# A change to a kernel

A Trainium2 kernel in Tile for eight cores. Each change is traced through the code before it is run; then its result is given, and at the end why.

## The inputs

From the reference program:

~~~python
D_MODEL = 1024
BATCH = 1
SEQ = 128
DEPTH = 2
DEC_BATCH = 1
DEC_SEQ = 256
PAST_LEN = 128
GRID_W = 64
N_HEADS = 8
N_KV_HEADS = 2
HEAD_DIM = 64
ATTN_W = N_HEADS * HEAD_DIM
KV_W = N_KV_HEADS * HEAD_DIM
POOL_WINDOWS = (2, 4, 8, 16)
POOL_GROUPS = len(POOL_WINDOWS)
POOL_GROUP_W = 128
POOL_W = POOL_GROUPS * POOL_GROUP_W
A_IN_W = ATTN_W + 2 * KV_W + POOL_W
MIX_W = ATTN_W + POOL_W
CONV_W = D_MODEL
CONV_K = 3
PEER_HEADS = 8
PEER_NKEYS = 128
PEER_EXPERTS = PEER_NKEYS * PEER_NKEYS
PEER_TOPK = 16
PEER_DK = 128
PEER_BLOCK = 128
Q_BLOCK = 128
ROPE_THETA = 10000.0
N_ATTN_LAYERS = (DEPTH + 1) // 2
N_CONV_LAYERS = DEPTH // 2
EPS = 1e-6
kernel_name = "hybrid_diffusion_attn_pool_conv_peer_step"
_drawn_inputs = setup_float32
def setup_float32(seed: int = 0) -> dict:
    key = jax.random.key(0)
    ks = jax.random.split(key, 24)
    def nrm(k, shape, s):
        return jax.random.normal(k, shape, jnp.float32) * s
    D = D_MODEL
    return {
        "x_prompt": nrm(ks[0], (BATCH, SEQ, D), 1.0),
        "x_sample": nrm(ks[1], (DEC_BATCH, DEC_SEQ, D), 1.0),
        "cache_k": nrm(ks[2], (DEC_BATCH, N_ATTN_LAYERS, PAST_LEN, N_KV_HEADS, HEAD_DIM), 1.0),
        "cache_v": nrm(ks[3], (DEC_BATCH, N_ATTN_LAYERS, PAST_LEN, N_KV_HEADS, HEAD_DIM), 1.0),
        "c": nrm(ks[4], (DEC_BATCH, D), 1.0),
        "c_ctx": nrm(ks[5], (D,), 1.0),
        "mod_w": nrm(ks[6], (DEPTH, D, 6 * D), 0.5 * D ** -0.5),
        "mod_b": nrm(ks[7], (DEPTH, 6 * D), 0.02),
        "norm1_g": 1.0 + nrm(ks[8], (DEPTH, D), 0.02),
        "norm2_g": 1.0 + nrm(ks[9], (DEPTH, D), 0.02),
        "a_in_w": nrm(ks[10], (N_ATTN_LAYERS, D, A_IN_W), D ** -0.5),
        "a_out_w": nrm(ks[11], (N_ATTN_LAYERS, MIX_W, D), MIX_W ** -0.5),
        "q_norm_g": 1.0 + nrm(ks[12], (N_ATTN_LAYERS, HEAD_DIM), 0.02),
        "k_norm_g": 1.0 + nrm(ks[13], (N_ATTN_LAYERS, HEAD_DIM), 0.02),
        "pool_w": nrm(ks[14], (N_ATTN_LAYERS, POOL_GROUPS, POOL_GROUP_W, POOL_GROUP_W), POOL_GROUP_W ** -0.5),
        "pool_scale": 0.5 + nrm(ks[15], (N_ATTN_LAYERS, POOL_W), 0.1),
        "c_in_w": nrm(ks[16], (N_CONV_LAYERS, D, 3 * CONV_W), D ** -0.5),
        "c_conv_w": nrm(ks[17], (N_CONV_LAYERS, CONV_K, CONV_W), CONV_K ** -0.5),
        "c_out_w": nrm(ks[18], (N_CONV_LAYERS, CONV_W, D), CONV_W ** -0.5),
        "peer_wq": nrm(ks[19], (DEPTH, D, PEER_HEADS * 2 * PEER_DK), D ** -0.5),
        "peer_subkeys": nrm(ks[20], (DEPTH, 2, PEER_NKEYS, PEER_DK), PEER_DK ** -0.5),
        "peer_u": nrm(ks[21], (DEPTH, PEER_EXPERTS, D), D ** -0.5),
        "peer_v": nrm(ks[22], (DEPTH, PEER_EXPERTS, D), 0.5),
        "final_g": 1.0 + nrm(ks[23], (D,), 0.02),
    }
def setup_float32(seed=0):
    import zlib
    import numpy as np
    out = dict(_drawn_inputs(seed))
    spreads = {}
    factors = {'cache_k': 3.857,
     'cache_v': 3.38,
     'norm1_g': 2.959,
     'norm2_g': 3.024,
     'q_norm_g': 8.0,
     'k_norm_g': 2.819,
     'final_g': 2.918}
    for name, (base, spread) in spreads.items():
        noise = np.random.default_rng([zlib.crc32(name.encode()), seed]).standard_normal(out[name].shape)
        drawn = base * np.exp(spread * noise) if base else spread * noise
        out[name] = __import__('jax').numpy.asarray(drawn.astype(out[name].dtype))
    for name, factor in factors.items():
        out[name] = (out[name] * factor).astype(out[name].dtype)
    return out
def setup_inputs():
    return {k: jnp.asarray(v).astype(jnp.bfloat16) for k, v in setup_float32(0).items()}
~~~

## The kernel

This version passes the check below. Parts that the changes do not touch are left out, as marked.

~~~python
import numpy as np
from concourse import mybir, bass
BF = mybir.dt.bfloat16
F32 = mybir.dt.float32
F16 = mybir.dt.float16
I32 = mybir.dt.int32
OP = mybir.AluOpType
AF = mybir.ActivationFunctionType
AX = mybir.AxisListType
SH = ("core_a", "core_b", "hbm")
GROUPS = [list(range(8))]
EPS = 1e-6
# ... lines 13 to 54 left out
    for g, win in enumerate((2, 4, 8, 16)):
# ... lines 56 to 63 left out
def _body(tc, ins, outs):
    nc = tc.nc
    V, S, P, T = nc.vector, nc.scalar, nc.gpsimd, nc.tensor
    pid = nc.partition_id()
    rope_c = nc.inline_tensor(_rope_tables(), "rope_tab")
    band_c = nc.inline_tensor(_bands(), "band_tab")
    NT = (16, 32)
    NA = (128, 256)
    A, B = 0, 1
# ... lines 73 to 81 left out
    def next_phase(outs_, n):
        if phase[0] is not None:
            phase[0].close()
        phase[0] = Phase(outs_, n) if n else None
    def exch(out, in_, **kw):
        sem = phase[0].sems.pop(0)
        inc = phase[0].cc.remote_dma_broadcast_einops(out, in_, remote_sem=sem, **kw)
        phase[0].cc.wait_inc(sem, inc, acquire=[out])
    def gate(dma, on):
        tc.add_manual_dep(dma.ins, on.ins.name,
                          mybir.DependencyInfo(mybir.DependencyClass.Sync, mybir.DependencyReason.DATA))
# ... lines 93 to 97 left out
    with tc.sbuf_pool(name="sb", bufs=1) as sb, \
# ... lines 99 to 101 left out
        def pt(shape, dt, tag, name):
            return ps.tile(shape, dt, tag=tag, name=name, bufs=banks[tag])
        one_a = sb.tile([128, 1], F32, name="one_a")
        V.memset(one_a[:], 0.0)
        warm = sb.tile([128, 1], F32, name="warm")
        crow = sb.tile([16, 128], BF, name="crow")
        nc.sync.dma_start(out=crow[0:8, :], in_=ins["c_ctx"].rearrange("(k p) -> k p", p=128))
        S.dma_start(out=crow[8:16, :], in_=ins["c"][0].rearrange("(k p) -> k p", p=128))
        S.activation(warm[:], one_a[:], AF.Exp)
        vrow = sb.tile([128, 128], BF, name="vrow")
        V.memset(vrow[:], 0.0)
        r0 = 0
# ... lines 114 to 120 stand in the diff
            n = len(t.shape)
            if n == 2:
                return t[:]
            names = " ".join("abcdef"[:n - 1])
            return t[:].rearrange(f"p {names} -> p ({names})")
        ma = {l: sb.tile([128, 8, 12], F32, name=f"ma{l}") for l in range(2)}
        mixr, halls, hks = {}, {}, {}
        def rx_mix(l):
# ... lines 129 to 138 stand in the diff
        next_phase([flat(ma[0])] + rx_mix(0) + rx_hall(0, 1) + rx_hk(0, B), 6)
# ... lines 140 to 150 stand in the diff
            r = []
            for c in range(3):
                mw = uvt(f"modw{l}_{c}")[:].rearrange("p (k c) -> p k c", k=8)
                nc.sync.dma_start(out=mw, in_=ins["mod_w"][l].rearrange("(k p) c -> p k c", p=128)[
                    :, :, c * 256:c * 256 + 256])
                r.append(mw)
            return r
        for t in (1, 2):
# ... lines 159 to 177 stand in the diff
        T.transpose(cp_[:], crow[:], ident[0:16, 0:16])
        cvec = sb.tile([128, 16], F32, name="cvec")
        V.tensor_copy(cvec[:], cp_[:])
        sg = sb.tile([128, 16], F32, name="sg")
        S.activation(sg[:], cvec[:], AF.Exp, scale=-1.0)
        V.tensor_scalar(sg[:], sg[:], 1.0, None, OP.add)
        V.reciprocal(sg[:], sg[:])
# ... lines 185 to 197 stand in the diff
            V.tensor_scalar(v[:], in_, n * EPS, None, OP.add)
            S.activation(v[:], v[:], AF.Sqrt)
            V.reciprocal(out, v[:])
        mods, late = {}, {}
        def modulation_mm(l, modw, mp, ms):
            for m in ms:
                for k in range(8):
                    T.matmul(mp[:, m, :], lhsT=modw[m // 2][:, k, (m % 2) * 128:(m % 2) * 128 + 128], rhs=sc[:, k, :],
                             start=(k == 0), stop=(k == 7))
        def modulation_x(l, mp):
            mine = sb.tile([128, 6, 2], F32, name=f"mine{l}")
            late["mine"] = V.tensor_tensor(mine[:], mp[:],
                            vcol("mod_b", 6 * l, 6 * l + 6).unsqueeze(2).to_broadcast([128, 6, 2]), OP.add)
            exch(ma[l][:], mine[:].rearrange("p m s -> p (m s)"), repeat="R p f -> S p R f")
        def modulation(l, modw):
            mp = pt([128, 6, 2], F32, "sc", f"mp{l}")
            modulation_mm(l, modw, mp, range(6))
            modulation_x(l, mp)
        def modulation_b(l):
            mv = ma[l][:].rearrange("p r (m s) -> p (r m) s", s=2).rearrange("p (t k) s -> p t k s", k=8)
            sca = sb.tile([128, 2, 8, 2], F32, name=f"sca{l}")
            for n, key in ((0, "n1"), (1, "n2")):
                i = V.scalar_tensor_tensor(sca[:, n], mv[:, 3 * n + 1], 1.0,
                                       vcol(key, 8 * l, 8 * l + 8).unsqueeze(2).to_broadcast([128, 8, 2]),
                                       OP.add, OP.mult)
            mods[l] = (mv, sca)
            return i
        def mvec(l, t, s):
            mv, sca = mods[l]
            src = sca[:, t // 3] if t % 3 == 1 else mv[:, t]
            return src[:, :, s:s + 1].to_broadcast([128, 8, NT[s]])
        preload(AF.Sqrt)
        ss = m0.tile([128, 3], F32, name="ss")
        rst = m0.tile([128, 3], F32, name="rst")
        xs = xt[:].bitcast(F16)
        win = m0.tile([128, 8, 320], BF, name="win")
# ... lines 234 to 244 stand in the diff
                hp = pt([128, 2, 384], F16, ("tr", "tr", "sc", "g")[k // 2], f"hp{k}")
            hps.append(hp[:, k % 2, :])
        mp0 = pt([128, 6, 2], F32, "sc", "mp0")
        for i, t in enumerate((1, 2, 0)):
            junk = m0.tile([128, 1024], BF, name="junk", tag="junk", bufs=2)
            S.activation(junk[:], xt[:, t, :], AF.Square, accum_out=ss[:, t:t + 1])
            rsq(rst[:, t:t + 1], ss[:, t:t + 1], 1024)
            V.tensor_scalar(xs[:, t, :], xt[:, t, :], rst[:, t:t + 1], None, OP.mult)
# ... lines 253 to 263 stand in the diff
        band = m0.tile([128, 640], F16, name="band")
        nc.sync.dma_start(out=band[:], in_=band_c[bass.ds(pid // 2, 1)].rearrange("a p f -> (a p) f"))
        poolw = m0.tile([128, 64], BF, name="poolw")
        nc.sync.dma_start(out=poolw[:], in_=ins["pool_w"][0, 0])
        pscb = m0.tile([128, 1], BF, name="pscb")
        nc.sync.dma_start(out=pscb[64:128, :], in_=ins["pool_scale"].rearrange("a p -> p a"))
        xo = m0.tile([48, 1024], BF, name="xo")
        nc.sync.dma_start(out=xo[0:16, :], in_=ins["x_prompt"][0, bass.ds(pid * 16, 16), :])
        nc.sync.dma_start(out=xo[16:48, :], in_=ins["x_sample"][0, bass.ds(pid * 32, 32), :])
        late["m0"] = modulation_b(0)
        gp = pt([128, 128], F32, "sc", "gp")
        T.matmul(gp[:], lhsT=ones[0:1, :], rhs=grow[:], start=True, stop=True)
        gain = m0.tile([128, 2, 64], F32, name="gain")
        gc = m0.tile([128, 2, 2, 64], F32, name="gc")
        gs = m0.tile([128, 2, 2, 64], F32, name="gs")
        def gains():
            V.tensor_copy(gain[:, 0, :], gp[:, 0:64])
            V.tensor_scalar(gain[:, 1, :], gp[:, 64:128], 8.0, None, OP.mult)
            for t in range(2):
                P.tensor_tensor(gc[:, t], gain[:], rope[:, t, 0:1, :].to_broadcast([128, 2, 64]), OP.mult)
                for a in range(2):
                    g4 = gain[:, a].rearrange("p (s h f) -> p s h f", s=2, h=2)
                    o4 = gs[:, t, a].rearrange("p (s h f) -> p s h f", s=2, h=2)
                    r4 = rope[:, t, 1].rearrange("p (s h f) -> p s h f", s=2, h=2)
# ... lines 288 to 297 left out
        zps = {t: pt([128, 320], F32, "mm", f"zp{t}") for t in (1, 2, 0)}
# ... lines 299 to 305 left out
        for ts in ((1, 2), (0,)):
# ... lines 307 to 312 left out
        for o, cols in ((0, bass.ds(576 - kv * 64, 64)), (64, bass.ds(704 - kv * 64, 64))):
# ... lines 314 to 316 left out
        vh = m0.tile([128, 4, 64], F16, name="vh")
# ... lines 318 to 324 left out
        def u_units(l, engs):
            uts, uns = [], {}
            def load(c, on=None):
                un = sb.tile([128, 2, 1024], BF, name=f"un{l}_{c}", tag="un", bufs=3)
# ... lines 329 to 332 left out
            def unit(c, j, eng):
                if j == 0:
                    uts.append(uvt(f"ut{l}_{c}")[:].rearrange("p (j k e) -> p j k e", j=2, k=8))
                un, ut = uns[c], uts[c]
# ... lines 337 to 354 left out
        def scorew_units(l, wq, sk, eng):
            skT = sb.tile([128, 2, 128], BF, name=f"skT{l}", tag="skT")
            wqT = uvt(f"wqT{l}")[:].rearrange("p (a k e) -> p a k e", a=2, k=8)
            ws = sb.tile([128, 8, 256], F16, name=f"ws{l}", tag="ws")
            def copy(o, i):
                if eng == "V":
                    V.tensor_copy(o, i)
                else:
                    S.copy(o, i)
# ... lines 364 to 373 left out
            def wsu(k):
                wsp = pt([128, 2, 2, 128], F32, "tr", "wsp")
# ... lines 376 to 378 left out
                copy(ws[:, k:k + 2, :], wsp[:].rearrange("p j a e -> p j (a e)"))
            return [skt, lambda: wqt(0), lambda: wqt(1)] + [(lambda k=k: wsu(k)) for k in range(0, 8, 2)], ws
        def load_v(l, c, vts, on):
            vt = uvt(f"vt{l}_{c}")[:].rearrange("p (j d) -> p j d", j=2)
            gate(nc.sync.dma_start(out=vt, in_=ins["peer_v"][l, c * 256:c * 256 + 256].rearrange(
                "(j p) d -> p j d", p=128)), on)
# ... lines 385 to 391 stand in the diff
        uload(2)
        wo0 = sb.tile([128, 8, 1024], BF, name="wo0", tag="wo")
        for h in range(2):
            gate(nc.sync.dma_start(out=wo0[64 * h:64 * h + 64],
                                   in_=ins["a_out_w"][0, 512 * h:512 * h + 512].rearrange("(r p) d -> p r d", p=64)),
                 mod0_done)
        modw1 = []
        def load_modw1(c):
            mw = uvt(f"modw1_{c}")[:].rearrange("p (k c) -> p k c", k=8)
            gate(nc.sync.dma_start(out=mw, in_=ins["mod_w"][1].rearrange("(k p) c -> p k c", p=128)[
# ... lines 402 to 408 left out
        vts0, vts1 = [], []
        for_u0 = iter(uu0)
        def fill(it, n=1):
            for _ in range(n):
                f = next(it, None)
                if f:
                    f()
        sqs = m0.tile([128, 6, 64], F32, name="sqs")
        s7 = m0.tile([128, 6], F32, name="s7")
        r7 = m0.tile([128, 6], F32, name="r7")
        qk = m0.tile([128, 3, 2, 64], F32, name="qk")
        qh = m0.tile([128, 3, 2, 64], F16, name="qh")
# ... lines 421 to 442 stand in the diff
        for h in range(2):
            V.tensor_tensor(o6[:, :, h], q6[:, :, 1 - h], g6[:, :, h], OP.mult)
        V.tensor_tensor(qh[:, 1:3], t1[:], t2[:], OP.add)
        qT = m0.tile([64, 384], F16, name="qT")
        kT = m0.tile([64, 512], F16, name="kT")
        qkb = pt([64, 640], F16, "sc", "qkb")
        T.transpose(qkb[:, 512:640], ckh[:], identh[:])
        for t in (1, 2):
            T.transpose(qkb[:, t * 128 - 128:t * 128], qh[:, t, 0, :], identh[:])
# ... lines 452 to 457 stand in the diff
        qka = pt([64, 256], F16, "sc", "qka")
        mx = m0.tile([128, 3], F32, name="mx")
        zs = m0.tile([128, 3], F32, name="zs")
        pr = m0.tile([128, 3, 384], F16, name="pr")
        pT = m0.tile([128, 896], F16, name="pT")
        sps = {}
        def scores(t):
            ks, n = (0, 128) if t == 0 else (128, 384)
            sps[t] = sp = pt([128, 512], F32, "mm", "sp")
# ... lines 467 to 487 left out
        dp = pt([128, 384], F32, "g", "dp")
        T.matmul(dp[:, 0:128], lhsT=ph[:, 0, :], rhs=band[:, 0:128], start=True, stop=True)
        for kt in range(2):
            T.matmul(dp[:, 128:384], lhsT=ph[:, 1 + kt, :], rhs=band[:, 128 + kt * 256:384 + kt * 256],
# ... lines 492 to 504 stand in the diff
        S.activation(mixs[B][64:128], yp[64:128, 128:384].rearrange("p (s t) -> p s t", s=8), AF.Copy,
                     scale=psc[64:128, :])
        soft2(0)
        opb = pt([128, 256], F32, "mm", "opb")
        for kt in range(3):
            T.matmul(opb[0:64, :], lhsT=vh[:, 1 + kt, :], rhs=pT[:, 128 + kt * 256:384 + kt * 256],
                     start=(kt == 0), stop=(kt == 2))
        V.tensor_copy(mixs[B][0:64], opb[0:64, :].rearrange("p (s t) -> p s t", s=8))
        def mix_exch(s, m):
            exch(mixr[s][:], m[:], rearrange="R p S f -> S p R f")
# ... lines 515 to 525 left out
        xp_ = pt([128, 8, 48], BF, "sc", "xp_")
        for k in range(8):
            T.transpose(xp_[:, k, :], xo[:, k * 128:k * 128 + 128], ident[0:48, 0:48])
        x = {}
        off = (0, 16)
        def xtile(s, name):
            return sb.tile([128, 8, NT[s]], F32, name=f"x{name}{s}", tag=f"x{s}", bufs=2)
# ... lines 533 to 545 stand in the diff
            oys[s] = yp = pt([128, 8, NT[s]], F32, "g" if s == A else "sc", f"oy{s}")
            for d in range(8):
# ... lines 548 to 560 stand in the diff
            v = wk.tile([128, w], F32, name="rnv", tag=f"rnv{w}", bufs=1)
            y = wk.tile([128, w], F32, name="rny", tag=f"rny{w}", bufs=1)
            a = wk.tile([128, w], F32, name="rna", tag=f"rna{w}", bufs=1)
            V.tensor_scalar(v[:], in_, n * EPS, None, OP.add)
# ... lines 565 to 573 stand in the diff
            for k in range(8):
                T.matmul(np_[:], lhsT=ones[:], rhs=q[:, k, :], start=(k == 0), stop=(k == 7))
            r = wk.tile([128, n], F32, name="nr", tag=f"nr{s}")
            if newton:
                rsq_newton(r[:], np_[:], 1024, n)
# ... lines 579 to 592 stand in the diff
            hall[s] = halls[l, n, s]
            exch(hall[s][:], hs[:], repeat="R p k t -> S p k R t")
        rt = {}
        def score_mm(s, ws):
            rt[s] = []
            for t in range(NA[s] // 128):
                sp = pt([128, 256], F32, "sc", "rsp")
                for k in range(8):
# ... lines 601 to 610 stand in the diff
                                       iota[:], OP.bitwise_and, OP.bitwise_or)
                sv = wk.tile([128, 2, 16], F32, name="sv", tag="sv")
                se2 = wk.tile([128, 2, 128], F32, name="se2", tag="se2")
                for a in range(2):
                    V.max(sv[:, a, 0:8], se[:, a, :])
                for a in range(2):
# ... lines 617 to 622 stand in the diff
                V.tensor_scalar(ix[:, 1, :], sv[:, 1, :].bitcast(I32), 127, None, OP.bitwise_and)
                cd = wk.tile([128, 70], F32, name="cd", tag="cd")
                pay = wk.tile([128, 70], I32, name="pay", tag="pay")
                for src, dst, op in ((sv, cd, OP.add), (ix, pay, OP.bitwise_or)):
                    for a0, na, nb, o in ((0, 2, 16, 0), (2, 6, 5, 32), (8, 8, 1, 62)):
                        V.tensor_tensor(dst[:, o:o + na * nb].rearrange("p (a b) -> p a b", a=na),
                                        src[:, 0, a0:a0 + na].unsqueeze(2).to_broadcast([128, na, nb]),
                                        src[:, 1, 0:nb].unsqueeze(1).to_broadcast([128, na, nb]), op)
                ct = wk.tile([128, 70], F32, name="ct", tag="ct")
                V.tensor_scalar(ct[:], cd[:], cd[:, 0:1], -VAL_RANGE, OP.subtract, OP.max)
                ki = wk.tile([128, 70], I32, name="ki", tag="ki")
                V.tensor_scalar(ki[:], ct[:], VAL_RANGE, VAL_ONE * 2 ** VAL_BITS, OP.add, OP.mult)
                kf = wk.tile([128, 70], F32, name="kf", tag="kf")
                V.scalar_tensor_tensor(kf[:].bitcast(I32), ki[:], -(2 ** VAL_BITS), pay[:], OP.bitwise_and,
                                       OP.bitwise_or)
                kf2 = wk.tile([128, 70], F32, name="kf2", tag="kf2")
# ... lines 639 to 648 stand in the diff
            V.tensor_scalar(qv[:], ki16, VAL_BITS, None, OP.logical_shift_right)
            e = wk.tile([128, nt, 16], F32, name="e", tag=f"e{s}", bufs=1)
            th = wk.tile([128, nt, 16], F32, name="th", tag=f"th{s}", bufs=1)
            S.activation(th[:], qv[:], AF.Tanh, scale=0.5 / VAL_ONE, bias=nrange[:])
            V.tensor_scalar(dec[:, 0], ki16, 7, 127, OP.logical_shift_right, OP.bitwise_and)
            V.tensor_scalar(dec[:, 1], ki16, 127, None, OP.bitwise_and)
            tt = wk.tile([128, nt, 3, 16], F16, name="tt", tag=f"tt{s}", bufs=1)
            V.tensor_copy(tt[:, :, 0:2, :].rearrange("p t j k -> p j t k"), dec[:])
            V.tensor_scalar(e[:], th[:], -1.0, 1.0, OP.mult, OP.add)
            V.reciprocal(e[:], e[:])
            V.scalar_tensor_tensor(e[:], th[:], 1.0, e[:], OP.add, OP.mult)
            z = wk.tile([128, nt], F32, name="z", tag=f"z{s}", bufs=1)
            V.tensor_reduce(z[:], e[:], AX.X, OP.add)
            V.reciprocal(z[:], z[:])
            V.tensor_tensor(tt[:, :, 2, :], e[:], z[:].unsqueeze(2).to_broadcast([128, nt, 16]), OP.mult)
            rt[s] = tt
        def hk_exch(s, l):
            nt = NA[s] // 128
            tp = pt([48, NA[s]], F16, "tr", "tp")
            for t in range(nt):
                T.transpose(tp[:, t * 128:t * 128 + 128], rt[s][:, t].rearrange("p j k -> p (j k)"), identh[:])
            ts = wk.tile([48, NA[s]], F16, name="ts", tag=f"ts{s}", bufs=1)
            V.tensor_copy(ts[:], tp[:])
            exch(hks[s][:], ts[:], rearrange="R (j k) (S t) -> S (R k) j t", sizes=dict(k=16))
        oab = {}
        def onehot(s, c):
            oa = pp.tile([128, 128, 16], F16, name="oa", tag="oa", bufs=2)
            ob = pp.tile([128, 128, 16], F16, name="ob", tag="ob", bufs=2)
            def bc(j):
                return hks[s][:, j, c * 16:c * 16 + 16].unsqueeze(1).to_broadcast([128, 128, 16])
            V.tensor_tensor(ob[:], ramp[:], bc(1), OP.is_equal)
            V.tensor_tensor(oa[:], ramp[:], bc(0), OP.is_equal)
            V.tensor_tensor(oa[:], oa[:], bc(2), OP.mult)
            oab[s, c] = (oa, ob)
        gsds = {}
        def gate_mm(s, c, n4):
# ... lines 685 to 688 left out
            gp = pt([128, 4, 128], F32, "g", "gp")
# ... lines 690 to 693 left out
        def rx_gr(l):
            for s, c in ((B, 0), (B, 1), (A, 0)):
                grs[s, c] = pp.tile([128, 8, 16, 16], F16, name=f"gr{l}{s}{c}", tag="gr", bufs=3)
            return [flat(grs[k]) for k in ((B, 0), (B, 1), (A, 0))]
        def rx_y(l, s):
            yrs[s] = [sb.tile([128, 8, CD[s], NT[s]], F16, name=f"yr{l}{s}", tag=f"yr{s}", bufs=8 // CD[s])
                      for _ in range(8 // CD[s])]
            return [flat(t) for t in yrs[s]]
# ... lines 702 to 715 left out
        def wmul(s, c):
            sl = slice(c * 16, c * 16 + 16)
            for j in range(0, 16, 8):
                a = acts[s][:, j:j + 8, :, sl].rearrange("p j r n -> p r j n")
                V.tensor_tensor(a, a, grs[s, c][:, :, j:j + 8, :], OP.mult)
        yrs = {}
        CD = (4, 2)
        def v_step(s, vts, l):
            cur = {}
            cd = CD[s]
            def step(d):
# ... lines 727 to 730 left out
                vp = pt([128, NA[s]], F32, "mm", "vpp")
# ... lines 732 to 740 left out
        def ysum_mm(s, cs):
            if cs[0] == 0:
                yrs[s, "p"] = pt([128, 8, NT[s]], F32, "sc", f"ysum{s}")
            ysum = yrs[s, "p"]
            cd = CD[s]
            for c in cs:
                for r in range(8):
                    T.matmul(ysum[:, cd * c:cd * c + cd, :], lhsT=identh[:], rhs=yrs[s][c][:, r], start=(r == 0),
                             stop=(r == 7))
        def ysum_x(s, l):
            gated_add(s, l, 5, yrs[s, "p"][:], f"v{l}")
        nq = {}
# ... lines 753 to 764 left out
        S.copy(vo[:, 0, :], vh[:, 0, :])
        S.copy(ok[:], zpo[:, 0:64])
        S.activation(oks[:], zpo[:, 0:64], AF.Square, accum_out=so[:])
        outproj_x(B, 0)
        P.tensor_tensor(ko[:, 0, :], qk[:, 0, 1, :], gain[:, 1, :], OP.mult)
        rsq(so[:], so[:], 64)
        V.scalar_tensor_tensor(ko[:, 1, :], ok[:], so[:], gain[:, 1, :], OP.mult, OP.mult)
        outproj_mm(A, wo0, 0)
        norm_gather(B, 0, 1, *nq[B])
        outproj_x(A, 0)
        sw0[3]()
# ... lines 776 to 786 stand in the diff
        flush()
        load_cin(1)
        nc.sync.dma_start(out=outs[2][0, 0], in_=ko[:])
        nc.sync.dma_start(out=outs[3][0, 0], in_=vo[:])
        m0p.__exit__(None, None, None)
        ppp = tc.sbuf_pool(name="pp", bufs=1, reuse_waits="tile")
        pp = ppp.__enter__()
        wo1 = sb.tile([128, 8, 1024], BF, name="wo1", tag="wo")
        def load_wo1(q):
            gate(nc.sync.dma_start(out=wo1[:, 2 * q:2 * q + 2, :], in_=ins["c_out_w"][0].rearrange(
                "(r p) d -> p r d", p=128)[:, 2 * q:2 * q + 2, :]), last["i"])
        def gq(s, c, a, b):
            def f():
                for n4 in range(a, b):
                    gate_mm(s, c, n4)
                if b == 4:
                    gate_ex(s, c)
            return f
        def join(*ds):
            r = {}
            for d in ds:
                for i, f in d.items():
                    r.setdefault(i, []).extend(f)
            return r
# ... lines 811 to 832 stand in the diff
                    4: [gq(A, 0, 3, 4)], 6: [lambda: wmul(A, 0)]}
        def load_wq1():
            late["wq"] = scorew_load(1, last["i"])
        uu1, uts1, uload = u_units(1, "VSSVSVSVSSSSSSSS")
        uload1 = uload
        peer_u(0, uts0, ws0, vts0, for_u0, ({}, {
            2: [lambda: load_cin(2)], 8: [lambda: load_modw1(0)], 13: [lambda: load_modw1(1)],
        }))
        for_u1 = iter(uu1)
        late["sw"] = []
        def load_wq1b():
            load_wq1()
            sw, late["ws1"] = scorew_units(1, *late["wq"], "V")
            late["sw"] += sw
        def sw1():
            late["sw"].pop(0)()
        run(8, v_step(B, vts0, 0), join(a_gates(), {
            0: [lambda: load_modw1(2), load_wq1b],
# ... lines 851 to 862 stand in the diff
            3: [lambda: norm_gather(B, 1, 0, *nq[B])],
        })
        cps = {}
        def conv_mm(s):
            cps[s] = []
            for j in (1, 2, 0):
                cp = pt([128, NA[s]], F32, "mm", f"cp{j}")
# ... lines 870 to 873 left out
        def conv_rest(s):
# ... lines 875 to 881 left out
            V.tensor_scalar(cy[:], ups[:, 0:n], vcol("cw", 0, 1), None, OP.mult)
            V.scalar_tensor_tensor(cy[:], ups[:, 1:n + 1], vcol("cw", 1, 2), cy[:], OP.mult, OP.add)
            V.scalar_tensor_tensor(cy[:], ups[:, 2:n + 2], vcol("cw", 2, 3), cy[:], OP.mult, OP.add)
            mixc = sb.tile([128, 8, NT[s]], F16, name=f"mixc{s}", tag=f"mixs{s}")
            V.tensor_tensor(mixc[:], cps[s][2][:].rearrange("p (r t) -> p r t", r=8),
                            cy[:].rearrange("p (r t) -> p r t", r=8), OP.mult)
            mix_exch(s, mixc)
        conv_mm(B)
        conv_rest(B)
        ysum_mm(A, (0, 1))
        ysum_x(A, 0)
# ... lines 893 to 943 stand in the diff
~~~

## The check

Each version is built for the chip and then run in the instruction-level simulator with its race detector on. The run must end, and the outputs must be finite and agree with the reference within bounds. A version can fail by a data race, a semaphore race, a deadlock, NaN or inf, wrong values, a read of memory that it has not written, or a refusal by the build. The simulator fills memory that was never written with NaN and refuses most reads of bytes that still belong to an earlier tile. Tile gives a tile its slot at its first write; tiles of one tag take their slots in the order in which the code first writes them, while other ready work may be reordered; a deadlock over slots is found when the kernel is built. The race detector takes semaphore waits and drains, with what follows from them, as order. Queue order serves between TensorE's matmuls and transposes, except in the row-tile case below; on another engine it does not order a compute instruction's write after an earlier compute instruction's read, whatever the distance. It also counts as data races, when nothing orders them, two engines on one PSUM bank and 32-partition quadrant, reads included; two matmuls from different row tiles of one tiling mode into one bank and quadrant; and two Pool instructions in which different Q7 cores both read or both write the same 16 partitions, the cores being counted from each operand's start partition. A wait on an engine's compute instruction covers its earlier compute instructions. Most reads of SBUF or PSUM bytes last written under another tensor's name are refused, padding included.

## Change 1, to the kernel above

~~~diff
--- before.py
+++ after.py
@@ -114,7 +114,7 @@
         rows = {}
         def addrows(key, ap, n):
             nonlocal r0
-            S.dma_start(out=vrow[r0:r0 + n, :], in_=ap)
+            P.dma_start(out=vrow[r0:r0 + n, :], in_=ap)
             rows[key] = r0
             r0 += n
         def flat(t):
@@ -129,10 +129,10 @@
             for s in (B, A):
                 mixr[s] = sb.tile([128, 8, NT[s]], F16, name=f"mixr{l}{s}", tag=f"mixr{s}")
             return [flat(mixr[s]) for s in (B, A)]
-        def rx_hall(l, n):
-            for s in (B, A):
+        def rx_hall(l, n, ss=(B, A)):
+            for s in ss:
                 halls[l, n, s] = sb.tile([128, 8, 8, NT[s]], F16, name=f"hall{l}{n}{s}", tag=f"hall{n}{s}")
-            return [flat(halls[l, n, s]) for s in (B, A)]
+            return [flat(halls[l, n, s]) for s in ss]
         def rx_hk(l, s):
             hks[s] = sb.tile([128, 3, NT[s]], F16, name=f"hk{l}{s}", tag=f"hk{s}")
             return [flat(hks[s])]
@@ -140,11 +140,6 @@
         m0p = tc.sbuf_pool(name="m0", bufs=1)
         m0 = m0p.__enter__()
         xt = m0.tile([128, 3, 1024], BF, name="xt")
-        addrows("mod_b", ins["mod_b"].rearrange("l (m p) -> (l m) p", p=128), 12)
-        addrows("n1", ins["norm1_g"].rearrange("l (k p) -> (l k) p", p=128), 16)
-        addrows("n2", ins["norm2_g"].rearrange("l (k p) -> (l k) p", p=128), 16)
-        addrows("fg", ins["final_g"].rearrange("(k p) -> k p", p=128), 8)
-        addrows("cw", ins["c_conv_w"][0], 3)
         def uvt(name):
             return sb.tile([128, 2048], BF, name=name, tag="uv", bufs=16)
         def load_modw(l):
@@ -159,19 +154,28 @@
             nc.sync.dma_start(out=xt[:, t, :], in_=ins["x_sample"][0, t * 128 - 128:t * 128, :])
         nc.sync.dma_start(out=xt[:, 0, :], in_=ins["x_prompt"][0])
         modw0 = load_modw(0)
-        grow = m0.tile([1, 128], BF, name="grow")
-        S.dma_start(out=grow[:, 0:64], in_=ins["q_norm_g"][:, :])
-        S.dma_start(out=grow[:, 64:128], in_=ins["k_norm_g"][:, :])
         ident = sb.tile([128, 128], BF, name="ident")
         V.memset(ident[:], 0.0)
         P.affine_select(ident[:], ident[:], pattern=[[-1, 128]], compare_op=OP.not_equal, fill=1.0, base=0,
                         channel_multiplier=1)
+        addrows("mod_b", ins["mod_b"].rearrange("l (m p) -> (l m) p", p=128), 12)
+        addrows("n1", ins["norm1_g"].rearrange("l (k p) -> (l k) p", p=128), 16)
+        addrows("n2", ins["norm2_g"].rearrange("l (k p) -> (l k) p", p=128), 16)
+        addrows("fg", ins["final_g"].rearrange("(k p) -> k p", p=128), 8)
+        addrows("cw", ins["c_conv_w"][0], 3)
+        grow = m0.tile([1, 128], BF, name="grow")
+        P.dma_start(out=grow[:, 0:64], in_=ins["q_norm_g"][:, :])
+        P.dma_start(out=grow[:, 64:128], in_=ins["k_norm_g"][:, :])
         identh = sb.tile([128, 128], F16, name="identh")
         V.tensor_copy(identh[:], ident[:])
         ones = sb.tile([128, 128], BF, name="ones")
         V.memset(ones[:], 1.0)
         nrange = sb.tile([128, 1], F32, name="nrange")
         V.memset(nrange[:], -VAL_RANGE / 2)
+        def keep_warm(n):
+            wz = pt([128, 128], F32, "mm", "wz")
+            for _ in range(n):
+                T.matmul(wz[:], lhsT=ones[:], rhs=ones[:], start=True, stop=True)
         def preload(func):
             S.activation(warm[:], one_a[:], func)
         cp_ = pt([128, 16], BF, "tr", "cp_")
@@ -185,13 +189,9 @@
         sc = sb.tile([128, 8, 2], F16, name="sc")
         V.tensor_tensor(sc[:].rearrange("p k s -> p s k"), cvec[:].rearrange("p (s k) -> p s k", s=2),
                         sg[:].rearrange("p (s k) -> p s k", s=2), OP.mult)
-        vp = pt([128, 128], BF, "tr", "vp")
-        T.transpose(vp[:], vrow[:], ident[:])
         vec = sb.tile([128, 128], F32, name="vec")
-        V.tensor_copy(vec[:], vp[:])
         def vcol(key, a, b):
             return vec[:, rows[key] + a:rows[key] + b]
-        V.tensor_scalar(vec[:, rows["n1"]:rows["fg"] + 8], vec[:, rows["n1"]:rows["fg"] + 8], 32.0, None, OP.mult)
         def rsq(out, in_, n):
             w = in_.shape[-1]
             v = wk.tile([128, w], F32, name="rsv", tag=f"rsv{w}")
@@ -234,11 +234,11 @@
         wino = m0.tile([128, 8, 128], BF, name="wino")
         aw = ins["a_in_w"][0].rearrange("(k p) c -> p k c", p=128)
         kv = pid // 4
-        for o, cols in ((0, bass.ds(pid * 64, 64)), (64, bass.ds(kv * 64 + 512, 64))):
+        for o, cols in ((0, bass.ds(pid * 64, 64)), (64, bass.ds(kv * 64 + 512, 64)),
+                        (128, bass.ds(kv * 64 + 640, 64))):
             nc.sync.dma_start(out=win[:, :, o:o + 64], in_=aw[:, :, cols])
-        wz = pt([128, 128], F32, "mm", "wz")
-        for _ in range(16):
-            T.matmul(wz[:], lhsT=ones[:], rhs=ones[:], start=True, stop=True)
+        nc.sync.dma_start(out=win[:, :, 192:320], in_=aw[:, :, bass.ds(pid // 2 * 128 + 768, 128)])
+        keep_warm(16)
         hps = []
         for k in range(8):
             if k % 2 == 0:
@@ -253,11 +253,14 @@
             for k in range(8):
                 T.transpose(hps[k][:, t * 128:t * 128 + 128], xs[:, t, k * 128:k * 128 + 128], identh[:])
             modulation_mm(0, modw0, mp0, (2 * i, 2 * i + 1))
+        vp = pt([128, 128], BF, "sc", "vp")
+        T.transpose(vp[:], vrow[:], ident[:])
+        V.tensor_copy(vec[:], vp[:])
+        V.tensor_scalar(vec[:, rows["n1"]:rows["fg"] + 8], vec[:, rows["n1"]:rows["fg"] + 8], 32.0, None, OP.mult)
         modulation_x(0, mp0)
-        gate(nc.sync.dma_start(out=win[:, :, 128:192], in_=aw[:, :, bass.ds(kv * 64 + 640, 64)]), late["mine"])
-        nc.sync.dma_start(out=win[:, :, 192:320], in_=aw[:, :, bass.ds(pid // 2 * 128 + 768, 128)])
+        keep_warm(16)
         rope = m0.tile([128, 2, 2, 64], F32, name="rope")
-        nc.sync.dma_start(out=rope[:], in_=rope_c[:])
+        gate(nc.sync.dma_start(out=rope[:], in_=rope_c[:]), late["mine"])
         ckv = m0.tile([128, 2, 64], BF, name="ckv")
         nc.sync.dma_start(out=ckv[:, 0, :], in_=ins["cache_k"][0, 0, :, 0, :])
         nc.sync.dma_start(out=ckv[:, 1, :], in_=ins["cache_v"][0, 0, :, 0, :])
@@ -385,7 +388,7 @@
             vts += [vt[:, 0], vt[:, 1]]
         wq0, sk0 = scorew_load(0, mod0_done)
         sw0, ws0 = scorew_units(0, wq0, sk0, "S")
-        uu0, uts0, uload = u_units(0, "S")
+        uu0, uts0, uload = u_units(0, "SV" + "S" * 14)
         last = {"i": mod0_done}
         uload(0)
         uload(1)
@@ -421,22 +424,22 @@
         ph = m0.tile([128, 3, 128], F16, name="ph")
         t1 = m0.tile([128, 2, 2, 64], F32, name="t1")
         t2 = m0.tile([128, 2, 2, 64], F32, name="t2")
-        for t in (1, 2, 0):
-            S.activation(sqs[:, 2 * t:2 * t + 2].rearrange("p a d -> p (a d)"), zps[t][:, 0:128], AF.Square)
-        V.tensor_reduce(s7[:], sqs[:], AX.X, OP.add)
+        def sq(ts, a, b):
+            for t in ts:
+                S.activation(sqs[:, 2 * t:2 * t + 2].rearrange("p a d -> p (a d)"), zps[t][:, 0:128], AF.Square)
+            V.tensor_reduce(s7[:, a:b], sqs[:, a:b], AX.X, OP.add)
+            rsq(r7[:, a:b], s7[:, a:b], 64)
+        sq((1, 2), 2, 6)
         sw0[0]()
-        rsq(r7[:], s7[:], 64)
-        sw0[1]()
         def qn(t):
             V.tensor_tensor(qk[:, t], zps[t][:, 0:128].rearrange("p (a d) -> p a d", a=2),
                             r7[:, 2 * t:2 * t + 2].unsqueeze(2).to_broadcast([128, 2, 64]), OP.mult)
         qn(1)
         qn(2)
+        sq((0,), 0, 2)
         preload(AF.Exp)
-        for t in (1, 2, 0):
-            S.copy(ph[:, t, :], zps[t][:, 192:320])
-            S.copy(vh[:, t, :], zps[t][:, 128:192])
-        V.tensor_tensor(t1[:], qk[:, 1:3], gc[:], OP.mult)
+        sw0[1]()
+        P.tensor_tensor(t1[:], qk[:, 1:3], gc[:], OP.mult)
         q6 = qk[:, 1:3].rearrange("p t a (s h f) -> p (t a s) h f", s=2, h=2)
         g6 = gs[:].rearrange("p t a (s h f) -> p (t a s) h f", s=2, h=2)
         o6 = t2[:].rearrange("p t a (s h f) -> p (t a s) h f", s=2, h=2)
@@ -452,6 +455,9 @@
             T.transpose(qkb[:, t * 128 + 128:t * 128 + 256], qh[:, t, 1, :], identh[:])
         V.tensor_copy(qT[:, 128:384], qkb[:, 0:256])
         S.copy(kT[:, 128:512], qkb[:, 256:640])
+        for t in (1, 2, 0):
+            S.copy(ph[:, t, :], zps[t][:, 192:320])
+            S.copy(vh[:, t, :], zps[t][:, 128:192])
         sw0[2]()
         qn(0)
         V.tensor_tensor(qh[:, 0], qk[:, 0], gain[:], OP.mult)
@@ -492,13 +498,14 @@
                      start=(kt == 0), stop=(kt == 1))
         dT = m0.tile([128, 384], F16, name="dT")
         S.copy(dT[:], dp[:])
-        fill(for_u0, 1)
+        keep_warm(8)
         ptb = pt([128, 3, 256], F16, "sc", "ptb")
         for t in (1, 2):
             for kt in range(3):
                 T.transpose(ptb[:, kt, (t - 1) * 128:t * 128], pr[:, t, kt * 128:kt * 128 + 128], identh[:])
         V.tensor_copy(pT[:, 128:512], ptb[:].rearrange("p a b -> p (a b)")[:, 0:384])
         S.copy(pT[:, 512:896], ptb[:].rearrange("p a b -> p (a b)")[:, 384:768])
+        keep_warm(5)
         yp = pt([128, 384], F32, "g", "yp")
         T.matmul(yp[64:128, :], lhsT=poolw[:], rhs=dT[:], start=True, stop=True)
         mixs = {s: sb.tile([128, 8, NT[s]], F16, name=f"mixs{s}", tag=f"mixs{s}") for s in (B, A)}
@@ -533,13 +540,14 @@
         for s in (B, A):
             x[s] = xtile(s, "0")
             x0_done = V.tensor_copy(x[s][:], xp_[:, :, off[s]:off[s] + NT[s]])
+        fill(for_u0, 2)
         def ftile(s, name, dt=F32):
             return wk.tile([128, 8, NT[s]], dt, name=name, tag=f"{name}{s}", bufs=1)
-        def gated_add(s, l, t, src, name):
+        def gated_add(s, l, t, src, name, e=None):
             o = ftile(s, "go")
             V.tensor_tensor(o[:], src, mvec(l, t, s), OP.mult)
             xn = xtile(s, name)
-            V.tensor_tensor(xn[:], x[s][:], o[:], OP.add)
+            (e or V).tensor_tensor(xn[:], x[s][:], o[:], OP.add)
             x[s] = xn
         oys = {}
         def outproj_mm(s, wo, l):
@@ -548,13 +556,13 @@
                 for r in range(8):
                     T.matmul(yp[:, d, :], lhsT=wo[:, r, d * 128:d * 128 + 128], rhs=mixr[s][:, r, :], start=(r == 0),
                              stop=(r == 7))
-        def outproj_x(s, l):
-            gated_add(s, l, 2, oys[s][:], f"m{l}")
-            nq[s] = norm_a_l(s, l, 1)
-        def norm_a(s, gain_):
+        def outproj_x(s, l, e=None):
+            gated_add(s, l, 2, oys[s][:], f"m{l}", e)
+            nq[s] = norm_a_l(s, l, 1, e)
+        def norm_a(s, gain_, e=None):
             xa = ftile(s, "xa")
             q = ftile(s, "nq", BF)
-            V.tensor_tensor(q[:], x[s][:], x[s][:], OP.mult)
+            (e or V).tensor_tensor(q[:], x[s][:], x[s][:], OP.mult)
             P.tensor_tensor(xa[:], x[s][:], gain_, OP.mult)
             return xa, q
         def rsq_newton(out, in_, n, w):
@@ -565,9 +573,10 @@
             V.tensor_scalar(y[:].bitcast(I32), v[:].bitcast(I32), 1, None, OP.logical_shift_right)
             V.tensor_scalar(y[:].bitcast(I32), y[:].bitcast(I32), -1.0, float(0x5f3759df), OP.mult, OP.add)
             for i in range(3):
-                V.scalar_tensor_tensor(a[:], y[:], -0.5, y[:], OP.mult, OP.mult)
-                V.tensor_tensor(a[:], a[:], v[:], OP.mult)
-                V.scalar_tensor_tensor(out if i == 2 else y[:], a[:], 1.5, y[:], OP.add, OP.mult)
+                P.tensor_tensor(a[:], y[:], y[:], OP.mult)
+                P.tensor_tensor(a[:], a[:], v[:], OP.mult)
+                P.tensor_scalar(a[:], a[:], -0.5, 1.5, OP.mult, OP.add)
+                P.tensor_tensor(out if i == 2 else y[:], a[:], y[:], OP.mult)
         def norm_b(s, xa, q, out, shift, newton=False):
             n = NT[s]
             np_ = pt([128, n], F32, "g" if s == A else "sc", "np_")
@@ -579,14 +588,15 @@
             else:
                 rsq(r[:], np_[:], 1024)
             rb = r[:].unsqueeze(1).to_broadcast([128, 8, n])
+            e = P if newton else V
             if shift is None:
-                V.tensor_tensor(out, xa[:], rb, OP.mult)
+                e.tensor_tensor(out, xa[:], rb, OP.mult)
             else:
-                V.tensor_tensor(xa[:], xa[:], rb, OP.mult)
-                return V.tensor_tensor(out, xa[:], shift, OP.add)
+                e.tensor_tensor(xa[:], xa[:], rb, OP.mult)
+                return e.tensor_tensor(out, xa[:], shift, OP.add)
         hall = {}
-        def norm_a_l(s, l, n):
-            return norm_a(s, mvec(l, 3 * n + 1, s))
+        def norm_a_l(s, l, n, e=None):
+            return norm_a(s, mvec(l, 3 * n + 1, s), e)
         def norm_gather(s, l, n, xa, q, newton=False):
             hs = ftile(s, "hs", F16)
             last["i"] = norm_b(s, xa, q, hs[:], mvec(l, 3 * n, s), newton)
@@ -601,10 +611,12 @@
                     T.matmul(sp[:], lhsT=hall[s][:, k].rearrange("p r t -> p (r t)")[:, t * 128:t * 128 + 128],
                              rhs=ws[:, k, :], start=(k == 0), stop=(k == 7))
                 rt[s].append(sp)
+        tks = {}
         def topk(s):
-            nt = NA[s] // 128
-            K16 = wk.tile([128, nt, 16], F32, name="K16", tag=f"K16{s}", bufs=1)
-            for t in range(nt):
+            for t in range(NA[s] // 128):
+                topk_a(s, t)
+                topk_b(s, t)
+        def topk_a(s, t):
                 sp = rt[s][t]
                 se = wk.tile([128, 2, 128], F32, name="se", tag="se")
                 V.scalar_tensor_tensor(se[:].rearrange("p a e -> p (a e)").bitcast(I32), sp[:].bitcast(I32), -128,
@@ -617,6 +629,12 @@
                     V.match_replace(se2[:, a, :], sv[:, a, 0:8], se[:, a, :], -3.0e38)
                 for a in range(2):
                     V.max(sv[:, a, 8:16], se2[:, a, :])
+                tks[s, t] = sv
+        def topk_b(s, t):
+                sv = tks[s, t]
+                if t == 0:
+                    tks[s] = wk.tile([128, NA[s] // 128, 16], F32, name="K16", tag=f"K16{s}", bufs=1)
+                K16 = tks[s]
                 ix = wk.tile([128, 2, 16], I32, name="ix", tag="ix")
                 V.tensor_scalar(ix[:, 0, :], sv[:, 0, :].bitcast(I32), 127, 7, OP.bitwise_and,
                                 OP.logical_shift_left)
@@ -639,10 +657,9 @@
                 V.max(K16[:, t, 0:8], kf[:])
                 V.match_replace(kf2[:], K16[:, t, 0:8], kf[:], -1.0)
                 V.max(K16[:, t, 8:16], kf2[:])
-            rt[s] = K16
         def decode(s):
             nt = NA[s] // 128
-            K16 = rt[s]
+            K16 = tks[s]
             ki16 = K16[:].bitcast(I32)
             dec = wk.tile([128, 2, nt, 16], I32, name="dec", tag=f"dec{s}", bufs=1)
             qv = wk.tile([128, nt, 16], I32, name="qv", tag=f"qv{s}", bufs=1)
@@ -776,11 +793,12 @@
         sw0[4]()
         sw0[5]()
         sw0[6]()
+        keep_warm(20)
         norm_gather(A, 0, 1, *nq[A])
         preload(AF.Gelu)
         fill(for_u0, 1)
         flush()
-        fill(for_u0, 1)
+        keep_warm(8)
         score_mm(B, ws0)
         topk(B)
         fill(for_u0, 2)
@@ -811,22 +829,23 @@
         def gphase(l):
             if l == 0:
                 return rx_gr(0) + rx_hk(0, A) + rx_y(0, B) + [flat(ma[1])], 9
-            fas.update({s: sb.tile([NT[s], 8, 1024], BF, name=f"fa{s}", tag="wo") for s in (B,)})
-            return rx_gr(1) + rx_hk(1, A) + rx_y(1, B) + rx_y(1, A) + [flat(fas[B])], 11
-        fas = {}
+            fins.update({s: sb.tile([128, 8, 8, NT[s]], F16, name=f"fin{s}", tag=f"hall0{s}") for s in (B, A)})
+            return rx_hall(1, 1, (A,)) + rx_gr(1) + rx_hk(1, A) + rx_y(1, B) + rx_y(1, A) + [flat(fins[B]), flat(fins[A])], 13
+        fins = {}
         def peer_u(l, uts, ws, vts, units, extra):
             run(16, u_step(B, uts), join(extra[0], {
-                4: [lambda: score_mm(A, ws)],
-                5: [lambda: decode(B), lambda: topk(A)],
-                8: [lambda: hk_exch(B, l), lambda: next_phase(*gphase(l)), lambda: onehot(B, 0), lambda: onehot(B, 1)],
+                5: [lambda: decode(B)],
+                7: [lambda: hk_exch(B, l), lambda: next_phase(*gphase(l))],
+                9: [lambda: onehot(B, 0)],
+                11: [lambda: score_mm(A, ws), lambda: onehot(B, 1), lambda: topk(A)],
                 12: [gq(B, 0, 0, 1)], 13: [gq(B, 0, 1, 2)], 14: [gq(B, 0, 2, 3)], 15: [gq(B, 0, 3, 4)],
             }, {j: [lambda: fill(units)] for j in range(16)},
                 {2 * i: [lambda c=c: load_v(l, c, vts, last["i"])]
                  for i, c in enumerate(range(len(vts) // 2, 8))}))
             run(16, u_step(A, uts), join({
-                0: [gq(B, 1, 0, 1)], 2: [gq(B, 1, 1, 2)], 4: [gq(B, 1, 2, 3)], 6: [gq(B, 1, 3, 4)],
-                7: [lambda: decode(A)], 10: [lambda: hk_exch(A, l)],
-                12: [lambda: wmul(B, 0), lambda: wmul(B, 1), lambda: onehot(A, 0)],
+                1: [gq(B, 1, 0, 1)], 3: [gq(B, 1, 1, 2)], 5: [gq(B, 1, 2, 3)], 7: [gq(B, 1, 3, 4)],
+                10: [lambda: decode(A)], 13: [lambda: hk_exch(A, l), lambda: wmul(B, 0), lambda: wmul(B, 1),
+                                              lambda: onehot(A, 0)],
             }, extra[1]))
         def a_gates():
             return {0: [lambda: preload(AF.Sqrt)], 1: [gq(A, 0, 0, 1)], 2: [gq(A, 0, 1, 2)], 3: [gq(A, 0, 2, 3)],
@@ -851,12 +870,12 @@
             1: [lambda: uload1(0)],
             2: [lambda: uload1(1)],
             3: [lambda: load_wo1(0), sw1],
-            4: [lambda: load_wo1(1), lambda: modulation(1, modw1), sw1],
-            5: [lambda: load_wo1(2), sw1, lambda: fill(for_u1)],
-            6: [lambda: load_wo1(3), sw1, lambda: fill(for_u1), lambda: modulation_b(1)],
-            7: [sw1, lambda: fill(for_u1, 2), lambda: uload1(2)],
+            4: [lambda: load_wo1(1), sw1, lambda: fill(for_u1)],
+            5: [lambda: load_wo1(2), lambda: modulation(1, modw1), sw1, lambda: fill(for_u1)],
+            6: [lambda: load_wo1(3), sw1, lambda: fill(for_u1)],
+            7: [sw1, lambda: fill(for_u1), lambda: uload1(2), lambda: modulation_b(1)],
         }))
-        next_phase(rx_y(0, A) + rx_hall(1, 0) + rx_mix(1) + rx_hall(1, 1) + rx_hk(1, B), 9)
+        next_phase(rx_y(0, A) + rx_hall(1, 0) + rx_mix(1) + rx_hall(1, 1, (B,)) + rx_hk(1, B), 8)
         run(8, v_step(A, vts0, 0), {
             0: [lambda: ysum_mm(B, (0, 1, 2)), sw1, sw1],
             1: [lambda: ysum_mm(B, (3,)), lambda: ysum_x(B, 0), lambda: nq.update({B: norm_a_l(B, 1, 0)})],
@@ -893,51 +912,58 @@
         nq[A] = norm_a_l(A, 1, 0)
         fill(for_u1, 1)
         norm_gather(A, 1, 0, *nq[A])
+        keep_warm(10)
         outproj_mm(B, wo1, 1)
         outproj_x(B, 1)
         fill(for_u1, 1)
         flush()
+        keep_warm(8)
         norm_gather(B, 1, 1, *nq[B])
+        preload(AF.Gelu)
         conv_mm(A)
         conv_rest(A)
         flush()
         fill(for_u1, 3)
+        keep_warm(8)
         score_mm(B, late["ws1"])
-        outproj_mm(A, wo1, 1)
-        outproj_x(A, 1)
-        fill(for_u1, 2)
-        norm_gather(A, 1, 1, *nq[A])
-        preload(AF.Gelu)
         topk(B)
         flush()
-        peer_u(1, uts1, late["ws1"], vts1, for_u1, ({}, {}))
+        peer_u(1, uts1, late["ws1"], vts1, for_u1, ({
+            2: [lambda: outproj_mm(A, wo1, 1)], 6: [lambda: outproj_x(A, 1, P)],
+            8: [lambda: norm_gather(A, 1, 1, *nq[A], newton=True)]
+        }, {}))
         run(8, v_step(B, vts1, 1), a_gates())
         fss = {}
         def final_a(s):
             nq[s] = norm_a(s, vcol("fg", 0, 8).unsqueeze(2).to_broadcast([128, 8, NT[s]]))
         def final_b(s):
-            fn = ftile(s, "fn", BF)
-            norm_b(s, *nq[s], fn[:], None)
-            n = NT[s]
-            fp = pt([n, 1024], BF, "tr", "fp")
+            hs = ftile(s, "hs", F16)
+            norm_b(s, *nq[s], hs[:], None)
+            exch(fins[s][:], hs[:], repeat="R p k t -> S p k R t")
+        def final_t(s, t):
+            fp = pt([128, 1024], F16, "tr", "fp")
             for k in range(8):
-                T.transpose(fp[:, k * 128:k * 128 + 128], fn[:, k, :], ident[:])
-            fs = sb.tile([n, 1024], BF, name=f"fs{s}", tag="un", bufs=3)
-            V.tensor_copy(fs[:], fp[:])
-            if s == A:
-                fas[A] = sb.tile([n, 8, 1024], BF, name="faA", tag="wo")
-                next_phase([flat(fas[A])], 1)
-            fa = fas[s]
-            exch(fa[:], fs[:], repeat="R p f -> S p R f")
-            nc.sync.dma_start(out=outs[s][0].rearrange("(r t) d -> t r d", r=8), in_=fa[:])
+                T.transpose(fp[:, k * 128:k * 128 + 128],
+                            fins[s][:, k].rearrange("p r t -> p (r t)")[:, t * 128:t * 128 + 128], identh[:])
+            fs = sb.tile([128, 1024], BF, name=f"fs{s}", tag="un", bufs=3)
+            if t == 0:
+                S.copy(fs[:, 0:512], fp[:, 0:512])
+                V.tensor_copy(fs[:, 512:1024], fp[:, 512:1024])
+            else:
+                V.tensor_copy(fs[:], fp[:])
+            nc.sync.dma_start(out=outs[s][0, t * 128:t * 128 + 128, :], in_=fs[:])
         run(8, v_step(A, vts1, 1), {
             0: [lambda: ysum_mm(B, (0, 1, 2))],
             1: [lambda: ysum_mm(B, (3,)), lambda: ysum_x(B, 1), lambda: final_a(B)],
             3: [lambda: final_b(B)],
         })
-        ysum_mm(A, (0, 1))
+        ysum_mm(A, (0,))
+        final_t(B, 0)
+        final_t(B, 1)
+        ysum_mm(A, (1,))
         ysum_x(A, 1)
         final_a(A)
         final_b(A)
+        final_t(A, 0)
         next_phase([], 0)
         ppp.__exit__(None, None, None)
~~~

### Trace

1. The diff in order.
- `addrows` and the two `grow` loads go from the ACT queue to Pool's; the five `addrows` calls move below `ident`.
- `rx_hall` gains `ss`.
- `keep_warm(n)` writes a "mm" PSUM tile `wz`; it replaces one block and is called in several places.
- `vp` (transpose of `vrow`) and the two writes of `vec` move from before `rsq` to after the transpose loop; `vp` changes tag from "tr" to "sc".
- `win` loads lose their gate; `rope` takes it.
- `uu0` engines change. `sq` splits the q/k statistics; `t1` goes to Pool; the `ph`/`vh` copies move after `kT`.
- `gated_add`, `norm_a`, `rsq_newton` and `norm_b` may use Pool.
- `topk` splits, with `K16` kept in `tks`.
- `gphase(1)` now lists hall A, `gr`, hk, y and `fins` (tag `hall0{s}`), 13 semaphores; the phase before has 8.
- `peer_u` is rescheduled; the final output is exchanged as `fins` and transposed by `final_t`.

2. Vector loads. `rows[key]` is filled at the `addrows` calls, in the same order, so the row numbers stand: 12+16+16+8+3 rows from r0=0 add 55, within 128. `V.memset(vrow[:], 0.0)` comes before them in code and Tile orders the overlapping writes. `vcol` is first called in `modulation_x(0, mp0)`, after both writes of `vec`. A plain DMA on Pool is legal. This closes.

3. PSUM slots: what does moved `vp` wait for? The counts in `banks` are left out; the printed tiles bound them.
- "mm": in the passing code `zps` makes three tiles. `s7` is reduced over squares of all three, `r7` follows, and only then do `qn(1)` and the `ph` copies finish with `zps[1]`. All three live together, so mm is at least 3.
- "sc": hp4 takes "sc" (`("tr", "tr", "sc", "g")[k // 2]`, k=4), then `mp0` takes "sc". `mp0` is filled while hp4 holds data for the first projection, so sc is at least 2.
- "g": hp6, at least 1.
- "tr": hp0 and hp2, both written in the first trip of the loop and again in the next two; 2 for that interleaving.
The sum is 3+2+1+2 = 8. The Trainium skill's PSUM page gives 8 banks of 2 KiB per partition, and a `[128, 2, 384]` F16 tile is 1536 bytes, one bank. The natural split is therefore mm 3, sc 2, g 1, tr 2, with nothing spare.

4. First writes on "sc", by hand.
- Trip i=0, t=1: transposes for k=0..7; at k=4 hp4 is first written, slot 0. `modulation_mm(0, modw0, mp0, (0, 1))` first writes `mp0`, slot 1.
- Trips i=1 (t=2) and i=2 (t=0) write more columns of the same two tiles.
- After the loop: `vp = pt([128, 128], BF, "sc", "vp")`, `T.transpose(vp[:], vrow[:], ident[:])`. This is the third "sc" tile, so it needs hp4 or `mp0` released.

5. Can `mp0` be released before `vp` is written? Its only reader is the `V.tensor_tensor(mine[:], mp[:], vcol("mod_b", ...), OP.add)` in `modulation_x`. That reads `vec`, written by `V.tensor_copy(vec[:], vp[:])`, which reads `vp`. So `mp0` waits for `vp`, and `vp` cannot take its slot. This half of the cycle is fully printed.

6. Can hp4 be released instead? No printed line before `modulation_x` reads `hps`. The readers stand in left-out lines after `late["m0"] = modulation_b(0)`. The values in `hps` are the normalised inputs without gain, scale or shift (`xs` is `xt` times `rst`). Layer 0's first modulation is not applied through `norm_gather`, which is called only for (0, 1), (1, 0) and (1, 1). The evacuation into the operand of the `win` matmuls is the natural place for it, and it then needs `mods[0]`. That needs `ma[0]`, filled by `exch` from `mine`, which again needs `vec` and `vp`. A raw copy out of `hps` before modulating would break this half; nothing printed suggests one.

7. Would reordering help? Tiles of one tag are first written in code order, so `vp` cannot come before hp4 or `mp0`. In the old code `vp` used "tr" before any `hp` tile existed, with `vec` written at once, so nothing later held it. With two "sc" slots the build finds: `vp` waits for a slot, slot 1 waits for `mine`, `mine` waits for `vec`, `vec` waits for `vp`; slot 0 waits for the same `mine`.

8. `keep_warm` on "mm". `wz` has no reader, so it is released after its own matmuls. The call after `modulation_x` precedes `zps` and takes one slot briefly. `keep_warm(8)` after `dp` and `keep_warm(5)` after `pT` queue behind the `sp` tiles, whose softmax does not need a later `wz`. No second cycle appears.

9. Moved `ph`/`vh` copies. They hold `zps` until after `kT`; `qkb` is on "sc", so `qT` and `kT` need no further "mm" slot. Closed.

10. Pool operands. `t1` reads `qk` and `gc`; `rsq_newton` works on `v`, `y`, `a` and `r`; `norm_b` uses `xa`, `r` and `mvec`; `gated_add` on Pool adds `x` and `o`. All are SBUF, and the PSUM reads (`src`, `np_`) stay on VectorE. The skill's rule that GpSimd cannot touch PSUM is kept.

11. Semaphore counts. `gphase(0)`: 3 gr, 1 hk, 4 y B, 1 `ma` = 9. The next phase: 2 y A, 2 hall0, 2 mix, hall1 B, hk B = 8. `gphase(1)`: hall1 A, 3 gr, hk A, 4+2 y, 2 `fins` = 13. In `peer_u(1)`, `hk_exch(B)` precedes `next_phase` at 7 and A's `norm_gather` follows at 8, in the new phase. Counts agree.

12. `fins` reuses `hall0{s}`, whose last readers are the layer-1 conv projections, issued before `peer_u(1)`. `final_t` reads `(r t)` columns, token r·32+t for B and r·16+t for A, matching `pid * 32` and `pid * 16`. `fs` is fully written before its DMA. `topk_b` creates `K16` at t=0 and `decode` reads `tks[s]`. These close.

13. Weighing. The one fault is the slot cycle of steps 4 to 7: `vp` as third "sc" tile while hp4 and `mp0` both wait on its result. It is met at build, ahead of anything at run time, and does not depend on the schedule if "sc" has two banks. The doubt lies in the unseen `banks` and the unseen evacuation of `hps`. The forecast is a deadlock found when the kernel is built.

Verdict before the run: it deadlocks (chance of passing: 17 in 100).

### Result

The version deadlocked.

~~~text
concourse.bass_interp.DeadlockException: Deadlock detected!
Tile vp_298 (needed by I-299, InstMatmult from kernel.py::257) is waiting for a slot of tag 'sc' of pool 'ps' (bufs=2); all of that tag's slots are held by hp4_202, mp0_204.
If the tiles on a line above must be live at the same time, raise bufs= for their tag or give some of them another tag.
Core 0, ins I-300, InstTensorCopy from kernel.py::258 deadlocked waiting for instruction I-299, InstMatmult from kernel.py::257 to complete in instruction I-300
Core 0, ins I-301, InstTensorScalarPtr from kernel.py::259 deadlocked waiting for instruction I-300, InstTensorCopy from kernel.py::258 to complete in instruction I-301
Core 0, ins I-303, InstTensorTensor from kernel.py::209 deadlocked waiting for instruction I-300, InstTensorCopy from kernel.py::258 to complete in instruction I-303
Core 0, ins I-303, InstTensorTensor from kernel.py::209 deadlocked waiting for instruction I-301, InstTensorScalarPtr from kernel.py::259 to start in instruction I-303
Core 0, ins I-304, InstRemoteDMABroadcastHostgenTriggerAnt from kernel.py::88 deadlocked waiting for instruction I-303, InstTensorTensor from kernel.py::209 to complete in instruction I-304
Core 0, ins I-305, InstRemoteWaitInc from kernel.py::89 deadlocked waiting for instruction I-304, InstRemoteDMABroadcastHostgenTriggerAnt from kernel.py::88 to complete in instruction I-305
Core 0, ins I-307, InstMatmult from kernel.py::178 deadlocked waiting for instruction I-299, InstMatmult from kernel.py::257 to start in instruction I-307
Core 0, ins I-308, InstMatmult from kernel.py::178 deadlocked waiting for instruction I-307, InstMatmult from kernel.py::178 to start in instruction I-308
Core 0, ins I-309, InstMatmult from kernel.py::178 deadlocked waiting for instruction I-308, InstMatmult from kernel.py::178 to start in instruction I-309
Core 0, ins I-310, InstMatmult from kernels/tile_own_7ae2535c541
~~~

## Trying a fix

Steps 4 to 7 found it: `vp_298` (I-299) waits for tag 'sc', bufs=2, held by `hp4_202` and `mp0_204`; I-303, reader of `mp0`, waits for I-300 and I-301. The repair must give `vp` a slot independent of `vec`: "mm", where only `wz` precedes it.

~~~diff
--- before.py
+++ after.py
@@ -254,5 +254,5 @@
                 T.transpose(hps[k][:, t * 128:t * 128 + 128], xs[:, t, k * 128:k * 128 + 128], identh[:])
             modulation_mm(0, modw0, mp0, (2 * i, 2 * i + 1))
-        vp = pt([128, 128], BF, "sc", "vp")
+        vp = pt([128, 128], BF, "mm", "vp")
         T.transpose(vp[:], vrow[:], ident[:])
         V.tensor_copy(vec[:], vp[:])
~~~

The earlier "mm" tile `wz` has no reader, so `vp` gets a slot at once, and its only reader `V.tensor_copy(vec[:], vp[:])` frees it before `zps` needs all three. No bank is added, and the 256-byte row fits one. The remaining risk is a fault hidden behind this build stop: the later `keep_warm` tiles, the moved `ph`/`vh` copies, or the rescheduled phases with their slots in left-out lines. Chance of passing: 77 in 100.

The patched version passed the check.

The pass confirms that `vp` under "mm" breaks the slot cycle, and that no other fault stops this version in the simulator; it was not run on a chip. The patch cures the fault and keeps the whole change. That "mm" has three slots rested on the left-out `banks`; that only `wz` precedes `vp` there can be read in the printed lines and the diff. Giving `mp0` the tag "mm" instead is another place, untested.

## Why change 1 failed

The deciding rule comes from the check and the message: tiles of one tag are first written in code order, and each needs a free slot. That `hp4` waits for the modulation remains likely, since its readers are left out. Before the change `vp` stood under "tr", ahead of every `hp` tile, and `vec` was written at once, so no tile's release depended on a later `vp`.

On a chip. The build stops while the instructions are being ordered, so no program exists and nothing reaches a chip.

The trace in hindsight. The forecast of the trace was right, and steps 4, 5 and 7 decided it. With `banks` left out, step 3 could only infer two "sc" slots from its lower bounds and the eight banks; the message confirms it with `bufs=2`. Step 6 rested on left-out readers of `hps`; the message settles that hp4 held its slot, not which reader keeps it. Step 2 holds: it concerns the rows of `vrow` and the code order around `vec`, not the slot. The build that failed settled none of steps 8 to 12; the patched version, which contains the same code, passed the check, which bears out their conclusion that these parts bring no failure, though not each argument for it.

To carry over. When a PSUM tile's first write is moved later or its tag changed, list which tiles hold that tag's slots at that point, and check whether any of them can be released without the moved tile's own result.
